# A change to a kernel

A Trainium2 kernel in raw Bass. Each change is traced through the code before it is run; then its result is given, and at the end why.

## The inputs

From the reference program:

~~~python
D_MODEL = 1024
BATCH = 1
SEQ = 512
DEPTH = 2
GRID_W = 64
ROPE_THETA = 10000.0
ATTN_HEADS = 8
ATTN_KV_HEADS = 2
ATTN_HEAD_DIM = 64
ATTN_WIDTH = ATTN_HEADS * ATTN_HEAD_DIM
KV_WIDTH = ATTN_KV_HEADS * ATTN_HEAD_DIM
Q_BLOCK = 128
CONV_CH = D_MODEL - ATTN_WIDTH
CONV_WIDTH = 31
CONV_PAD = CONV_WIDTH // 2
L0_IN = ATTN_WIDTH + 2 * KV_WIDTH + 2 * CONV_CH
RET_HEADS = 4
RET_KEY_DIM = D_MODEL // RET_HEADS
RET_VAL_DIM = 2 * RET_KEY_DIM
RET_QK_WIDTH = RET_HEADS * RET_KEY_DIM
RET_V_WIDTH = RET_HEADS * RET_VAL_DIM
L1_IN = 2 * RET_QK_WIDTH + 2 * RET_V_WIDTH
RET_CHUNK = 128
FFN_HIDDEN = -(-8 * D_MODEL // (3 * 256)) * 256
DEEPNORM_ALPHA = (2 * DEPTH) ** 0.25
DEEPNORM_BETA = (8 * DEPTH) ** -0.25
LN_EPS = 1e-5
RMS_EPS = 1e-6
kernel_name = 'hybrid_attn_conv_retention_encoder'
_drawn_inputs = setup_inputs
def setup_inputs(seed: int = 0) -> dict:
    key = jax.random.key(seed)
    ks = iter(jax.random.split(key, 40))
    def normal(shape, scale):
        return jax.random.normal(next(ks), shape, jnp.float32) * scale
    def gain(n):
        return 1.0 + normal((n,), 0.02)
    base_decay = jnp.asarray(np.log(1.0 - 2.0 ** (-5.0 - np.arange(RET_HEADS))), jnp.float32)
    d = D_MODEL
    inp = {}
    inp['x'] = normal((BATCH, SEQ, d), 1.0)
    inp['l0_w_in'] = normal((d, L0_IN), d ** -0.5)
    inp['l0_q_norm_g'] = gain(ATTN_HEAD_DIM)
    inp['l0_k_norm_g'] = gain(ATTN_HEAD_DIM)
    inp['l0_dw_w'] = normal((CONV_WIDTH, CONV_CH), CONV_WIDTH ** -0.5)
    inp['l0_dw_b'] = normal((CONV_CH,), 0.02)
    inp['l0_conv_norm_g'] = gain(CONV_CH)
    inp['l0_conv_norm_b'] = normal((CONV_CH,), 0.02)
    inp['l0_w_out'] = normal((ATTN_WIDTH + CONV_CH, d), (ATTN_WIDTH + CONV_CH) ** -0.5 * DEEPNORM_BETA)
    inp['l0_ln_mix_g'] = gain(d)
    inp['l0_ln_mix_b'] = normal((d,), 0.02)
    inp['l0_ffn_w_gate'] = normal((d, FFN_HIDDEN), d ** -0.5)
    inp['l0_ffn_w_up'] = normal((d, FFN_HIDDEN), d ** -0.5)
    inp['l0_ffn_w_down'] = normal((FFN_HIDDEN, d), FFN_HIDDEN ** -0.5 * DEEPNORM_BETA)
    inp['l0_ln_ffn_g'] = gain(d)
    inp['l0_ln_ffn_b'] = normal((d,), 0.02)
    inp['l1_w_in'] = normal((d, L1_IN), d ** -0.5)
    inp['l1_log_decay_fwd'] = base_decay * (1.0 + normal((RET_HEADS,), 0.05))
    inp['l1_log_decay_bwd'] = base_decay * (1.0 + normal((RET_HEADS,), 0.05))
    inp['l1_ret_norm_g'] = gain(RET_V_WIDTH)
    inp['l1_w_out'] = normal((RET_V_WIDTH, d), RET_V_WIDTH ** -0.5 * DEEPNORM_BETA)
    inp['l1_ln_mix_g'] = gain(d)
    inp['l1_ln_mix_b'] = normal((d,), 0.02)
    inp['l1_ffn_w_gate'] = normal((d, FFN_HIDDEN), d ** -0.5)
    inp['l1_ffn_w_up'] = normal((d, FFN_HIDDEN), d ** -0.5)
    inp['l1_ffn_w_down'] = normal((FFN_HIDDEN, d), FFN_HIDDEN ** -0.5 * DEEPNORM_BETA)
    inp['l1_ln_ffn_g'] = gain(d)
    inp['l1_ln_ffn_b'] = normal((d,), 0.02)
    return inp
def setup_inputs(seed=0):
    import zlib
    import numpy as np
    out = dict(_drawn_inputs(seed))
    spreads = {}
    factors = {'l0_q_norm_g': 8.0,
     'l0_k_norm_g': 8.0,
     'l0_dw_b': 8.0,
     'l0_conv_norm_g': 8.0,
     'l0_conv_norm_b': 8.0,
     'l1_ret_norm_g': 23.91,
     'l1_ln_mix_g': 2.69,
     'l1_ln_mix_b': 2.761,
     'l1_ln_ffn_g': 7.813,
     'l1_ln_ffn_b': 8.713}
    for name, (base, spread) in spreads.items():
        noise = np.random.default_rng([zlib.crc32(name.encode()), seed]).standard_normal(out[name].shape)
        drawn = base * np.exp(spread * noise) if base else spread * noise
        out[name] = __import__('jax').numpy.asarray(drawn.astype(out[name].dtype))
    for name, factor in factors.items():
        out[name] = (out[name] * factor).astype(out[name].dtype)
    return out
~~~

## The kernel

This version passes the check below. Parts that the changes do not touch are left out, as marked.

~~~python
from contextlib import ExitStack
import numpy as np
import concourse.bass as bass
from concourse import mybir
ALU = mybir.AluOpType
ACT = mybir.ActivationFunctionType
AX = mybir.AxisListType
F32 = mybir.dt.float32
F32R = mybir.dt.float32r
P = 128
SEQ = 512
D = 1024
TT = SEQ // P
KD = D // P
N = 512
# ... lines 16 to 18 left out
ALPHA = 4.0 ** 0.25
LN_EPS, RMS_EPS = 1e-5, 1e-6
GRID_W, THETA = 64, 10000.0
HEADS, KV, HD = 8, 2, 64
CT = 4
TAPS = 31
# ... lines 25 to 33 stand in the diff
C_RET = C_DOWN0 + NH // 2
C_OUT1 = C_RET + 6 * RH
C_FFN1 = C_OUT1 + 8
# ... lines 37 to 39 left out
SIDE_A, SIDE_B = (0, 1, 4, 5), (2, 3, 6, 7)
K_BANKS = (6, 7)
SCORE_BANKS, TURN_BANKS, OUT_BANKS, CONV_BANK, SPARE = (0, 1), (5, 2), (3, 6), 4, 7
# ... lines 43 to 57 stand in the diff
FREE = 4
def build_encoder(nc, ins, out):
    ctx = ExitStack()
    with ctx:
        top = [-(-nc.sbuf_base // 32) * 32]
        def place(name, shape, dt, at=None):
            size = 4 * int(np.prod(shape[1:]))
            offset = top[0] if at is None else at
# ... lines 66 to 78 left out
        tmp = [place(f"tmp{i}", [P, N], F32) for i in range(4)]
        ident = place("ident", [P, P], F32)
# ... lines 81 to 95 left out
        q_ms = place("q_ms", [P, TT, HEADS], F32)
        q_scale = place("q_scale", [P, TT, HEADS], F32)
        k_ms = place("k_ms", [P, TT, KV], F32)
        k_rstd = place("k_rstd", [P, TT, KV], F32)
        row_max = place("row_max", [P, STEPS], F32)
# ... lines 101 to 106 stand in the diff
        KB = 1024
        catT_hi = place("catT_hi", [P, KD, SEQ], F32R, work)
        catT_lo = place("catT_lo", [P, KD, SEQ], F32R, work + 16 * KB)
        q_roped = place("q_roped", [P, TT, HEADS * HD], F32, work)
        k_roped = place("k_roped", [P, TT, KV, 2, HD], F32, work + 8 * KB)
        q_sq = place("q_sq", [P, TT, HEADS * HD], F32, work + 12 * KB)
        k_sq = place("k_sq", [P, TT, KV * HD], F32, work + 20 * KB)
        k_turned = place("k_turned", [P, TT, KV * HD], F32, work + 22 * KB)
# ... lines 115 to 128 left out
        zpad = place("zpad", [P, CT, SEQ + 2 * PAD], F32, work + 80 * KB)
# ... lines 130 to 152 left out
        ps = ctx.enter_context(nc.psum_tensor("ps", [P, 8, N], F32))
# ... lines 154 to 166 left out
        chunk_used = sem("chunk_used")
        part_made = sem("part_made")
# ... lines 169 to 173 left out
        xT_lo_made = sem("xT_lo_made")
# ... lines 175 to 183 left out
        sig_made = sem("sig_made")
        z_made = sem("z_made")
# ... lines 186 to 196 left out
        v_lo_made = sem("v_lo_made")
# ... lines 198 to 200 left out
        k_roped_made = sem("k_roped_made")
        q_sq_made = sem("q_sq_made")
        q_ms_made = sem("q_ms_made")
# ... lines 204 to 206 left out
        q_roped_made = sem("q_roped_made")
        k_in_psum = sem("k_in_psum")
        q_in_psum = sem("q_in_psum")
        kT_hi_made = sem("kT_hi_made")
        kT_lo_made = sem("kT_lo_made")
# ... lines 212 to 249 left out
        g_read = sem("g_read")
        y_made = sem("y_made")
# ... lines 252 to 258 stand in the diff
        PM_OUT1B = PM_OUT1A + 3
        PM_FFN1 = PM_OUT1B + 3
# ... lines 261 to 263 left out
        W0, WO0 = by_row_tile(ins["l0_w_in"]), by_row_tile(ins["l0_w_out"])
# ... lines 265 to 269 left out
        class Chunk:
            def __init__(self, first, turn=0, stride=2):
                self.s = first % 2
                self.first = first
                self.c = first + stride * turn
                self.nth = first // 2 + stride // 2 * turn
                self.lo = self.c + 1 - 2 * sum(first >= seam for seam in SEAMS)
        def wait_split(eng, c):
            for n, seam in enumerate(SEAMS):
                if seam <= c < seam + 2:
                    eng.wait_ge(seam_lo_made, 2 * n + c - seam + 1)
                    return
            eng.wait_ge(lo_made, Chunk(c).lo)
        def load(eng, ch, src, looped=False):
            if looped:
                eng.wait_ge(lo_made, ch.lo - 2)
            elif ch.first >= 2:
                wait_split(eng, ch.first - 2)
            k, n = src.shape[1], src.shape[2]
            eng.dma_start(raw[ch.s][:].rearrange("p (k n) -> p k n", k=k), src)\
               .then_inc(raw_landed[ch.s], 16)
        def make_hi(act, ch):
            act.wait_ge(raw_landed[ch.s], 16 * ch.nth + 16)
            if ch.first >= 2:
                act.wait_ge(chunk_used, ch.c - 1)
            act.activation(w_hi[ch.s][:], raw[ch.s][:], ACT.Copy).then_inc(hi_made, 1)
        def make_lo(eng, ch, made=lo_made):
            eng.wait_ge(hi_made, ch.c + 1)
            eng.tensor_tensor(w_lo[ch.s][:], raw[ch.s][:], f32(w_hi[ch.s][:]), ALU.subtract)\
               .then_inc(made, 1)
        def y_bank(q):
            return SIDE_B[q] if q < 4 else (6, 7, 4, 5)[q % 4]
        block = ctx.enter_context(nc.Block())
        @block.sync
        def _(sp):
            def load_glu(p, part):
                col = A0 + 512 * part + 256 * p
# ... lines 307 to 314 stand in the diff
                             (conv_par[:], ins["conv_par"]),
# ... lines 316 to 326 stand in the diff
                sp.dma_start(ln_gb[:, 0, :], ins[f"{name}_g"].partition_broadcast(P)).then_inc(gb_landed, 16)
                sp.dma_start(ln_gb[:, 1, :], ins[f"{name}_b"].partition_broadcast(P)).then_inc(gb_landed, 16)
            def ffn_loads(layer, c_ffn, c_down):
                for i in range(2):
                    for k, w in enumerate((gate_w[layer], up_w[layer])):
                        load(sp, Chunk(c_ffn + 2 * i + k), w[:, :, i * 256:i * 256 + 256])
                with sp.Fori(2, NH // 2) as i:
                    load(sp, Chunk(c_ffn, i), gate_w[layer][:, :, bass.ds(i * 256, 256)], looped=True)
                    load(sp, Chunk(c_ffn + 1, i), up_w[layer][:, :, bass.ds(i * 256, 256)], looped=True)
                for j in range(NH // 2):
                    if j == 2:
                        sp.wait_ge(x_normed, 8 * (2 * layer + 1))
                        norm_params(2 * layer + 1, f"l{layer}_ln_ffn")
                    load(sp, Chunk(c_down + j), down_w[layer][:, 2 * j:2 * j + 2, :])
            sp.wait_ge(conv_turned, TT)
# ... lines 342 to 345 left out
            sp.wait_ge(x_normed, 8 * 2)
            sp.dma_start(rope1[:], ins["rope1"]).then_inc(rope1_landed, 16)
# ... lines 348 to 354 left out
            for j in range(8):
                if j == 2:
                    sp.wait_ge(rot_made, 4 * RH)
# ... lines 358 to 361 left out
            for t in range(TT):
                for half in range(2):
                    sp.wait_ge(x_normed, 8 * 3 + 2 * t + half + 1)
                    sp.dma_start(out[0, t * P:(t + 1) * P, N * half:N * half + N], x_tok[:, t, N * half:N * half + N])\
                        .then_inc(out_landed, 16)
            sp.wait_ge(out_landed, 16 * 2 * TT)
        @block.gpsimd
        def _(pool):
            own = [0]
            def mine(instruction):
                own[0] += 1
                instruction.then_inc(pool_own, 1)
                pool.wait_ge(pool_own, own[0])
# ... lines 375 to 379 left out
            nc.gpsimd.memset(zpad[:], 0.0).then_inc(consts_made, 1)
# ... lines 381 to 383 left out
            for x in range(2):
                for out_half, (a, b) in enumerate(((0, 1), (1, 0))):
                    for in_half, table in enumerate((a, b)):
                        dims = slice(HD // 2 * in_half, HD // 2 * (in_half + 1))
                        nc.gpsimd.tensor_tensor(rope_gain[:, :, x, out_half, dims], rope0[:, :, table, :],
                                                qk_gain[:, x, dims].unsqueeze(1).broadcast_to([P, TT, HD // 2]), ALU.mult)\
                            .then_inc(rope_gain_made, 1)
            added = [0]
            def add_taps(count):
                for a in range(added[0], min(added[0] + count, ADDED)):
                    own_tile = a < TAPS - 1
                    total = acc[:, 1, :] if own_tile else side_sum[:]
                    pool.wait_ge(part_tapped, a + (2 if own_tile else 3))
                    if a:
# ... lines 398 to 404 stand in the diff
                pool.wait_ge(k_turn_made, 2 * t + 2)
                for copy in range(2):
# ... lines 407 to 418 stand in the diff
                    pool.wait_ge(diag_lo_made, b - 1)
                nc.gpsimd.tensor_tensor(diag[:, b % 2, 0:BATCH, :], ident[:].unsqueeze(1).broadcast_to([P, BATCH, P]),
                                        conv_par[:, 3, first:first + BATCH].unsqueeze(2).broadcast_to([P, BATCH, P]),
# ... lines 422 to 431 stand in the diff
                    nc.gpsimd.tensor_tensor(acc[:, 2, :], acc[:, 2, :], side_sum[:], ALU.add).then_inc(part_added, 1)
                if s % 2 == 0 and b < BATCHES:
# ... lines 434 to 438 left out
                if s >= 8 and s % GROUP == 0:
# ... lines 440 to 444 left out
            def conv_rsqrt(t):
                pool.wait_ge(conv_var, t + 1)
                nc.gpsimd.tensor_tensor(rstd[:, t:t + 1], var_eps[:, t:t + 1], minus_half[:, 0:1], ALU.pow)\
                    .then_inc(conv_rstd, 1)
            def divide_outputs(n):
                t, steps = n // 2, slice(GROUP * n, GROUP * (n + 1))
                pool.wait_ge(o_copied, n + 1)
                if t >= 2 and n % 2 == 0:
                    pool.wait_ge(o_turned, t - 1)
                o = o_tok[:, t % 2, GROUP * HD * (n % 2):GROUP * HD * (n % 2 + 1)].rearrange("p (h d) -> p h d", d=HD)
                mine(nc.gpsimd.tensor_tensor(row_inv[:, steps], row_sum[:, steps], minus_one[:], ALU.pow))
                mine(nc.gpsimd.tensor_tensor(o, o_raw[n % 2][:, :, 0, :], o_raw[n % 2][:, :, 1, :], ALU.add))
                nc.gpsimd.tensor_tensor(o, o, row_inv[:, steps].unsqueeze(2).broadcast_to([P, GROUP, HD]), ALU.mult)\
# ... lines 458 to 465 stand in the diff
                nc.gpsimd.tensor_tensor(rstd[:, t:t + 1], var_eps[:, t:t + 1], minus_half[:, 0:1], ALU.pow)\
                    .then_inc(rstd_made, 1)
            def seam(d, c):
                norm_rstd(d, 0)
                norm_rstd(d, 1)
                make_lo(pool, Chunk(c), seam_lo_made)
                norm_rstd(d, 2)
                make_lo(pool, Chunk(c + 1), seam_lo_made)
# ... lines 474 to 482 left out
            with pool.Fori(0, RH) as h:
# ... lines 484 to 489 left out
                nc.gpsimd.tensor_tensor(mask[:], mask[:], mask_b[:], ALU.add).then_inc(exponent_made, 1)
# ... lines 491 to 499 left out
        def _(act):
# ... lines 501 to 512 left out
            tapped = [0]
            def tap_products(count):
                for n in range(tapped[0], min(tapped[0] + count, TAPS + HANDED)):
                    ct, k = (1, n) if n < TAPS else (2, n - HANDED)
                    tap, z = conv_par[:, ct, k:k + 1], zpad[:, ct, k:k + SEQ]
                    if n == 0:
                        act.wait_ge(par_landed, 16 * 6)
                        act.wait_ge(z_made, 2)
                        nc.scalar.activation(acc[:, 1, :], z, ACT.Identity, scale=tap,
                                             bias=conv_par[:, 1, TAPS:TAPS + 1]).then_inc(part_tapped, 1)
                    elif n == TAPS:
                        nc.scalar.activation(side_sum[:], z, ACT.Copy, scale=tap).then_inc(part_tapped, 1)
                    else:
                        a = n - 1 if n < TAPS else n - 2
                        if a >= 4:
# ... lines 528 to 578 stand in the diff
                nc.scalar.activation(z_hi[:], zpad[:, 3, :], ACT.Copy).then_inc(z_hi_made, 1)
            def attention_step(s):
                if s < STEPS:
                    t, h = s // HEADS, s % HEADS
                    act.wait_ge(max_made, s + 1)
                    if s >= 3:
                        act.wait_ge(prob_turned, s - 2)
                    nc.scalar.activation(tmp[s % 3][:], ps[:, SCORE_BANKS[s % 2], :], ACT.Exp, bias=neg_max[:, s:s + 1],
# ... lines 587 to 594 stand in the diff
                    if u >= 3:
                        act.wait_ge(head_done, u - 2)
# ... lines 597 to 615 left out
            def copy_outputs(n):
                act.wait_ge(head_done, GROUP * (n + 1))
# ... lines 618 to 628 left out
            for ct in range(CT):
                act.wait_ge(conv_back, ct + 1)
                nc.scalar.activation(swished[:, ct, :], ps[:, BACK_BANKS[ct], :], ACT.Silu,
                                     bias=conv_par[:, ct, TAPS + 2:TAPS + 3],
                                     scale=conv_par[:, ct, TAPS + 1:TAPS + 2]).then_inc(silu_made, 1)
                if ct == 0:
                    copy_outputs(STEPS // GROUP - 1)
            for ct in range(CT):
                act.wait_ge(silu_made, ct + 1)
                nc.scalar.activation(catT_hi[:, 4 + ct, :], swished[:, ct, :], ACT.Copy).then_inc(swish_hi_made, 1)
# ... lines 639 to 655 left out
            def swiglu(layer, c_ffn, c_down, pm):
                g0, f0 = NH * layer, (NH + 2) * layer
                with act.Fori(0, NH // 2) as i:
                    for m in range(2):
                        if m == 0:
                            act.wait_ge(part_made, pm + 2 * i + 1)
                        else:
                            make_hi(act, Chunk(c_ffn + 2, i))
                            act.wait_ge(chunk_used, c_ffn + 2 * i + 1)
                        act.wait_ge(up_read, f0 + 2 * i + m + 1)
                        nc.scalar.activation(tmp[m][:], ps[:, m, :], ACT.Silu).then_inc(gate_read, 1)
# ... lines 667 to 683 left out
            def head(h, between=lambda: None):
# ... lines 685 to 694 left out
                for t in range(TT):
                    if t < TT - 1:
                        act.wait_ge(part_made, PM_RET + 8 * h + 2 + t + 1)
                    else:
                        act.wait_ge(chunk_used, C_RET + 6 * h + 4)
                    nc.scalar.activation(rv_hi[:, t, :], ps[:, SIDE_B[t], :], ACT.Copy).then_inc(rv_hi_made, 1)
                make_hi(act, Chunk(C_RET + 5, h, 6))
                for kt in range(TT):
# ... lines 703 to 705 left out
                    nc.scalar.activation(sT_hi[:, kt % 2, :], tmp[kt % 2][:], ACT.Copy).then_inc(sT_hi_made, 1)
                make_hi(act, Chunk(C_RET + 6, h, 6))
                between()
                for t in range(TT):
                    if t < TT - 1:
                        act.wait_ge(part_made, PM_RET + 8 * h + 5 + t + 1)
                    else:
                        act.wait_ge(chunk_used, C_RET + 6 * h + 6)
# ... lines 714 to 717 left out
                    nc.scalar.activation(tmp[2 + t % 2][:], ps[:, SIDE_A[t], :], ACT.Silu).then_inc(g_read, 1)
# ... lines 719 to 735 left out
        def _(dve):
# ... lines 737 to 741 left out
            def mine(instruction, wait=True):
                instruction.then_inc(dve_own, 1)
                own.n += 1
                if wait:
                    dve.wait_ge(dve_own, own.value())
            def xT_tile_lo(stage, t):
                for half in range(2):
# ... lines 749 to 751 left out
                    nc.vector.tensor_tensor(xT_lo[spot], ps[:, t + 4 * half, :].rearrange("p (k c) -> p k c", c=P),
                                            f32(xT_hi[spot]), ALU.subtract).then_inc(xT_lo_made, 1)
            taps = [(0, k) for k in range(TAPS)] + [(2, k) for k in range(TAPS - HANDED)] \
                + [(3, k) for k in range(BATCH * BATCHES, TAPS)]
            tapped = [0]
            def conv(count):
                for ct, k in taps[tapped[0]:tapped[0] + count]:
                    if k == 0:
                        dve.wait_ge(par_landed, 16 * 6)
                        dve.wait_ge(z_made, ct + 1)
                        nc.vector.tensor_scalar(acc[:, ct, :], zpad[:, ct, k:k + SEQ], conv_par[:, ct, k:k + 1],
                                                conv_par[:, ct, TAPS:TAPS + 1], ALU.mult, ALU.add).then_inc(tap_done, 1)
                    else:
                        if (ct, k) == (3, BATCH * BATCHES):
                            dve.wait_ge(conv_copied, 1)
                        dve.wait_ge(tap_done, tapped[0])
                        nc.vector.scalar_tensor_tensor(acc[:, ct, :], zpad[:, ct, k:k + SEQ], conv_par[:, ct, k:k + 1],
                                                       acc[:, ct, :], ALU.mult, ALU.add).then_inc(tap_done, 1)
                    tapped[0] += 1
            for t in range(TT):
# ... lines 772 to 785 stand in the diff
                nc.vector.tensor_tensor(v_parts[:, t, :, 1, :], ps[:, SIDE_B[t], KV * HD:2 * KV * HD].rearrange("p (g d) -> p g d", d=HD),
                                        f32(v_parts[:, t, :, 0, :]), ALU.subtract).then_inc(v_lo_made, 1)
            def rope_tile(t, x, bank, heads, out, made):
                src = ps[:, bank, 0:heads * HD].rearrange("p (h d) -> p h d", d=HD)
                turned_halves = []
                for half in range(2):
                    dst = tmp[half][:, 0:heads * HD].rearrange("p (h d) -> p h d", d=HD)
                    mine(nc.vector.tensor_tensor(dst, src, rope_gain[:, t, x, half, :].unsqueeze(1).broadcast_to([P, heads, HD]),
                                                 ALU.mult), wait=half == 1)
                    turned_halves.append(dst.rearrange("p h (s d) -> p h s d", s=2))
                out = out.rearrange("p (h s d) -> p h s d", s=2, d=HD // 2)
                for half, op in ((0, ALU.subtract), (1, ALU.add)):
                    u = turned_halves[half]
                    nc.vector.tensor_tensor(out[:, :, half, :], u[:, :, 0, :], u[:, :, 1, :], op).then_inc(made, 1)
                dve.wait_ge(made, 2 * t + 2)
            def q_tile_lo(t):
# ... lines 802 to 810 stand in the diff
                mine(nc.vector.tensor_reduce(k_ms[:, t, :], k_sq[:, t, :].rearrange("p (h d) -> p h d", d=HD), AX.X, ALU.add))
                nc.vector.tensor_scalar(k_ms[:, t, :], k_ms[:, t, :], 1.0 / HD, RMS_EPS, ALU.mult, ALU.add)\
# ... lines 813 to 839 stand in the diff
                    dve.wait_ge(q_scale_made, t + 1)
                dve.wait_ge(scores_made, s + 1)
                mine(nc.vector.tensor_reduce(row_max[:, s:s + 1], ps[:, SCORE_BANKS[s % 2], :], AX.X, ALU.max))
                nc.vector.tensor_scalar(neg_max[:, s:s + 1], row_max[:, s:s + 1], q_scale[:, t, h:h + 1], -1.0,
# ... lines 844 to 850 stand in the diff
                if s == 1:
                    dve.wait_ge(z_hi_made, 1)
                    nc.vector.tensor_tensor(z_lo[:], zpad[:, 3, :], f32(z_hi[:]), ALU.subtract).then_inc(z_lo_made, 1)
                u = s - 3
                if 0 <= u < STEPS:
# ... lines 856 to 863 left out
                if s - 1 in CONV_TO_TOKENS:
                    t = CONV_TO_TOKENS.index(s - 1)
                    dve.wait_ge(conv_rstd, t + 1)
                    nc.vector.tensor_scalar(conv_norm[:, t, :], ps[:, CONV_BANK, :], moments[:, t, 0:1], rstd[:, t:t + 1],
                                            ALU.subtract, ALU.mult).then_inc(conv_normed, 1)
                if s in OUT_TO_FEATURES:
                    output_lo(OUT_TO_FEATURES.index(s))
            def variance(t, halves, made, eps):
                for i, x in enumerate(halves):
                    mine(nc.vector.bn_stats(stats[:, t, i, :], x), wait=(i == len(halves) - 1))
# ... lines 874 to 876 left out
                nc.vector.tensor_scalar(var_eps[:, t:t + 1], moments[:, t, 1:2], eps, None, ALU.add).then_inc(made, 1)
# ... lines 878 to 883 left out
            for ct in range(CT):
                dve.wait_ge(swish_hi_made, ct + 1)
# ... lines 886 to 890 left out
            def add_residual(t, half, made=None):
                cols = slice(N * half, N * half + N)
                added = nc.vector.scalar_tensor_tensor(x_tok[:, t, cols], x_tok[:, t, cols], ALPHA, ps[:, t + 4 * half, :],
                                                       ALU.mult, ALU.add, accum_out=x_sum[:, t, half:half + 1])
                if made is not None:
                    added.then_inc(made, 1)
                else:
                    mine(added, wait=(half == 1))
            def layer_norm(d, tile_sums, halves=(0, 1), turn=True):
                def centre(t):
# ... lines 901 to 906 left out
                    nc.vector.tensor_scalar(minus_mean[:, t:t + 1], *sums, -D ** -1.5, ALU.add, ALU.mult).then_inc(mean_made, 1)
# ... lines 908 to 912 left out
                    for half in range(2):
                        cols = slice(N * half, N * half + N)
                        mine(nc.vector.scalar_tensor_tensor(ps[:, t + 4 * half, :], x_tok[:, t, cols], x_mean[:, t:t + 1],
                                                            ln_gb[:, 0, cols], ALU.subtract, ALU.mult), wait=(half == 1))
                def scale(t):
                    dve.wait_ge(rstd_made, 4 * d + t + 1)
                    for half in range(2):
                        cols = slice(N * half, N * half + N)
                        nc.vector.scalar_tensor_tensor(x_tok[:, t, cols], ps[:, t + 4 * half, :], rstd[:, t:t + 1],
                                                       ln_gb[:, 1, cols], ALU.mult, ALU.add).then_inc(x_normed, 1)
# ... lines 923 to 966 left out
            def head(h, between=lambda: None):
# ... lines 968 to 1009 left out
                for t in range(TT):
                    dve.wait_ge(o_rstd, 4 * h + t + 1)
                    nc.vector.tensor_scalar(y_tok[:, bass.ds(h * TT * RV + t * RV, RV)], ps[:, SIDE_B[t], :], moments[:, t, 0:1],
                                            rstd[:, t:t + 1], ALU.subtract, ALU.mult).then_inc(o_normed, 1)
                make_lo(dve, Chunk(C_RET + 6, h, 6))
                between()
                for t in range(TT):
# ... lines 1017 to 1019 left out
                    nc.vector.tensor_tensor(y, y, tmp[2 + t % 2][:], ALU.mult).then_inc(y_made, 1)
# ... lines 1021 to 1043 left out
        def _(pe):
# ... lines 1045 to 1057 left out
            def feature_tiles(ch, banks, bank_free, tokens=slice(0, SEQ), final=True):
                hi, lo = weights(ch, KD)
                for m in range(2):
                    bank_free(m)
                    cols = slice(m * P, (m + 1) * P)
                    for k in range(KD):
                        last = product(ps[:, banks[m], tokens], (hi[:, k, cols], lo[:, k, cols]),
                                       (xT_hi[:, k, tokens], xT_lo[:, k, tokens]), k == 0, k == KD - 1)
                    if final:
                        last.then_inc(chunk_used if m else part_made, 1)
            def first_tiles(stage, chunks, split, bank_free, turns=lambda t: None):
                def before(half, j, m):
                    if half == 0:
                        bank_free(j, m)
                        if m == 1:
                            turns(2 + j)
                for half in range(2):
                    pe.wait_ge(xT_lo_made, 8 * stage + 4 * half + 4)
                    for j, ch in enumerate(chunks):
                        if half == 0:
                            split(j)
                        feature_tiles(ch, SIDE_A[2 * j:2 * j + 2], lambda m, j=j: before(half, j, m),
                                      slice(half * SEQ // 2, (half + 1) * SEQ // 2), half == 1)
            def token_tiles(chunks, banks, rows, cols, bank_free, after_first=lambda: None):
# ... lines 1082 to 1097 stand in the diff
            LAST_TAIL = ((0, 0), (0, 1), (1, 0), (1, 1), (0, 2), (1, 2), (0, 3), (1, 3))
            TAIL = ((0, 0), (0, 1), (1, 0), (0, 2), (1, 1), (0, 3), (1, 2), (1, 3))
            def out_projection(c, n, sT, ready, stage, order, before_tiles):
                def part(ch, k, row, t):
# ... lines 1102 to 1109 left out
                for j in range(n - 2):
# ... lines 1111 to 1123 left out
                    last.then_inc(chunk_used, 1)
                for j, t in LAST_TAIL if stage is None else TAIL:
# ... lines 1126 to 1131 left out
                    if t == TT - 1:
                        last.then_inc(chunk_used, 1)
                    elif j:
                        last.then_inc(part_made, 1)
# ... lines 1136 to 1143 left out
            pe.wait_ge(pool_own, 2)
            def turn_when_landed(t):
# ... lines 1146 to 1163 stand in the diff
                    last = nc.tensor.transpose(ps[:, SIDE_A[t], j * P:(j + 1) * P], q_roped[:, t, j * P:(j + 1) * P], ident[:])
                last.then_inc(q_in_psum, 1)
            def scores(s):
                t, h = s // HEADS, s % HEADS
                if s < 2:
                    pe.wait_ge(qT_lo_made, s + 1)
                else:
                    pe.wait_ge(exp_made, s - 1)
# ... lines 1172 to 1185 stand in the diff
                u = s - 2
                if 0 <= u < STEPS:
# ... lines 1188 to 1190 left out
                    if u == 1:
                        pe.wait_ge(z_made, 4)
# ... lines 1193 to 1235 left out
                if s == CONV_TO_FEATURES:
                    pe.wait_ge(conv_normed, TT)
                    pe.wait_ge(exp_made, STEPS)
# ... lines 1239 to 1369 left out
def kernel(**inputs):
# ... lines 1371 to 1384 left out
    for name, a in arrays.items():
        feed[f"in_{name}"] = _np.ascontiguousarray(a)
        ins[name] = nc.dram_tensor(f"in_{name}", a.shape, _mybir.dt.from_np(a.dtype), kind="ExternalInput").ap()
# ... lines 1388 to 1391 left out
~~~

## The check

Each version is built for the chip and then run in the instruction-level simulator with its race detector on. The run must end, and the outputs must be finite and agree with the reference within bounds. A version can fail by a data race, a semaphore race, a deadlock, NaN or inf, wrong values, a read of memory that it has not written, or a refusal by the build. The simulator fills memory that was never written with NaN and refuses most reads of bytes that still belong to an earlier tile.

## Change 1, to the kernel above

~~~diff
--- before.py
+++ after.py
@@ -25,9 +25,9 @@
 PAD = TAPS // 2
 RH, RK, RV = 4, 256, 512
 SPAN = 2 * SEQ - P
-C_GLU = (0, 5)
-C_KV = 2
-C_Q = 3
+C_KV = 0
+C_Q = 1
+C_GLU = (3, 5)
 C_OUT0 = 7
 C_FFN0 = 11
 C_DOWN0 = C_FFN0 + NH
@@ -43,15 +43,15 @@
 BACK_BANKS = (0, 1, 4, 7)
 BATCH = 4
 BATCHES = 7
-HANDED = 10
+HANDED = 16
 STEPS = HEADS * TT
 GROUP = 4
 OUT_TO_FEATURES = (14, 22, 30)
-CONV_TO_TOKENS = (23, 25, 27, 29)
-CONV_TO_FEATURES = STEPS
+CONV_TO_TOKENS = (27, 29, 31, 33)
+CONV_TO_FEATURES = STEPS + 3
 LAST_STEP = STEPS + 4
 OUT0_SPLIT_STEPS = (8, 16)
-SIDE_SUM_STEP = 21
+SIDE_SUM_STEP = 25
 OWN_PER_HEAD = 16
 DVE_TAPS = 2 * TAPS - HANDED + TAPS - BATCH * BATCHES
 ADDED = TAPS - 1 + HANDED - 1
@@ -101,6 +101,7 @@
         neg_max = place("neg_max", [P, STEPS], F32)
         row_sum = place("row_sum", [P, STEPS], F32)
         row_inv = place("row_inv", [P, STEPS], F32)
+        top[0] = -(-top[0] // P) * P
         work = top[0]
         hT_hi = place("hT_hi", [P, NH, SEQ], F32R, work)
         hT_lo = place("hT_lo", [P, NH, SEQ], F32R, work + NH * SEQ * 4)
@@ -252,7 +253,7 @@
         y_turned = sem("y_turned")
         yT_hi_made = sem("yT_hi_made")
         yT_lo_made = sem("yT_lo_made")
-        PM_GLU, PM_KV, PM_Q, PM_OUT0, PM_FFN0 = (0, 8), 2, 5, 10, 13
+        PM_KV, PM_Q, PM_GLU, PM_OUT0, PM_FFN0 = 0, 3, (6, 8), 10, 13
         PM_DOWN0 = PM_FFN0 + NH
         PM_RET = PM_DOWN0 + 3
         PM_OUT1A = PM_RET + RH * (2 + 3 + 3)
@@ -307,8 +308,9 @@
                 load(sp, Chunk(C_GLU[p] + part), W0[:, :, col:col + 256])
             for t in range(TT):
                 sp.dma_start(x_tok[:, t, :], ins["x"][0, t * P:(t + 1) * P, :]).then_inc(x_landed[t], 16)
-                if t % 2:
-                    load_glu(0, t // 2)
+                if t == 1:
+                    load(sp, Chunk(C_KV), W0[:, :, 512:768])
+            load(sp, Chunk(C_Q), W0[:, 0:4, 0:512])
             for dst, src in ((qk_gain[:, 0, :], ins["l0_q_norm_g"].partition_broadcast(P)),
                              (qk_gain[:, 1, :], ins["l0_k_norm_g"].partition_broadcast(P)),
                              (rope0[:], ins["rope0"]),
@@ -316,11 +318,10 @@
                              (decay[:], ins["decay"].partition_broadcast(P)),
                              (ret_gain[:], ins["ret_gain"])):
                 sp.dma_start(dst, src).then_inc(par_landed, 16)
-            load(sp, Chunk(C_KV), W0[:, :, 512:768])
-            for j in range(2):
-                load(sp, Chunk(C_Q + j), W0[:, 4 * j:4 * j + 4, 0:512])
-            for part in range(2):
-                load_glu(1, part)
+            load(sp, Chunk(C_Q + 1), W0[:, 4:8, 0:512])
+            for p in range(2):
+                for part in range(2):
+                    load_glu(p, part)
             for j in range(4):
                 load(sp, Chunk(C_OUT0 + j), WO0[:, 2 * j:2 * j + 2, :])
             def norm_params(d, name):
@@ -398,7 +399,6 @@
                         pool.wait_ge(part_added, a)
                     nc.gpsimd.tensor_tensor(total, total, tap_part[:, a % 4, :], ALU.add).then_inc(part_added, 1)
                     added[0] += 1
-            add_taps(6)
             for t in range(TT):
                 pool.wait_ge(k_ms_made, t + 1)
                 mine(nc.gpsimd.tensor_tensor(k_rstd[:, t, :], k_ms[:, t, :], minus_half[:, 0:KV], ALU.pow))
@@ -407,12 +407,10 @@
                     nc.gpsimd.tensor_tensor(k_roped[:, t, :, copy, :], k_turned[:, t, :].rearrange("p (h d) -> p h d", d=HD),
                                             k_rstd[:, t, :].unsqueeze(2).broadcast_to([P, KV, HD]), ALU.mult)\
                         .then_inc(k_roped_made, 1)
-            add_taps(20)
             for t in range(TT):
                 pool.wait_ge(q_ms_made, t + 1)
                 nc.gpsimd.tensor_tensor(q_scale[:, t, :], q_ms[:, t, :], minus_half[:, 0:HEADS], ALU.pow)\
                     .then_inc(q_scale_made, 1)
-            add_taps(TAPS - 1 - added[0])
             def diagonals(b):
                 first = BATCH * b
                 if b >= 2:
@@ -422,10 +420,10 @@
                                         ALU.mult).then_inc(diag_made, 1)
             for b in range(2):
                 diagonals(b)
+            add_taps(18)
             def attention_step(s):
                 b = s // 2
-                if s % 2:
-                    add_taps(1)
+                add_taps(1 + (s % 4 == 1))
                 if s == SIDE_SUM_STEP:
                     pool.wait_ge(tap_done, 2 * TAPS - HANDED)
                     pool.wait_ge(part_added, ADDED)
@@ -458,8 +456,9 @@
                     .then_inc(o_divided, 1)
             for s in range(STEPS):
                 attention_step(s)
-            for n in (STEPS // GROUP - 2, STEPS // GROUP - 1):
-                divide_outputs(n)
+            divide_outputs(STEPS // GROUP - 2)
+            conv_rsqrt(TT - 1)
+            divide_outputs(STEPS // GROUP - 1)
             def norm_rstd(d, t):
                 pool.wait_ge(var_made, 4 * d + t + 1)
                 mine(nc.gpsimd.tensor_scalar(var_eps[:, t:t + 1], var_eps[:, t:t + 1], LN_EPS, None, ALU.add))
@@ -528,51 +527,46 @@
                             act.wait_ge(part_added, a - 3)
                         nc.scalar.activation(tap_part[:, a % 4, :], z, ACT.Copy, scale=tap).then_inc(part_tapped, 1)
                     tapped[0] += 1
-            def glu_sigmoids(p):
-                for m in range(2):
-                    ct = 2 * p + m
-                    if p == 0:
-                        make_hi(act, Chunk(C_KV + m))
-                    if m == 0:
-                        act.wait_ge(part_made, PM_GLU[p] + 2)
-                    else:
-                        act.wait_ge(chunk_used, C_GLU[p] + 2)
-                    nc.scalar.activation(tmp[3 - m][:], ps[:, (SIDE_B if p else SIDE_A)[2 + m], :], ACT.Sigmoid)\
-                        .then_inc(sig_made, 1)
+            def glu_sigmoid(ct):
+                p, m = ct // 2, ct % 2
+                if m == 0:
+                    act.wait_ge(part_made, PM_GLU[p] + 2)
+                else:
+                    act.wait_ge(chunk_used, C_GLU[p] + 2)
+                nc.scalar.activation(tmp[3 - m][:], ps[:, SIDE_B[2 + m], :], ACT.Sigmoid).then_inc(sig_made, 1)
             def q_tile_hi(t):
                 act.wait_ge(q_in_psum, t + 1)
                 nc.scalar.activation(qT_hi[:, t, :, :], ps[:, SIDE_A[t], :].rearrange("p (j c) -> p j c", c=P), ACT.Copy)\
                     .then_inc(qT_hi_made, 1)
-            glu_sigmoids(0)
-            tap_products(7)
-            make_hi(act, Chunk(C_Q + 1))
             for t in range(TT):
                 act.wait_ge(part_made, PM_KV + t + 1) if t < TT - 1 else act.wait_ge(chunk_used, C_KV + 1)
                 nc.scalar.activation(k_sq[:, t, :], ps[:, SIDE_B[t], 0:KV * HD], ACT.Square).then_inc(k_sq_made, 1)
                 nc.scalar.activation(v_parts[:, t, :, 0, :], ps[:, SIDE_B[t], KV * HD:2 * KV * HD].rearrange("p (g d) -> p g d", d=HD),
                                      ACT.Copy).then_inc(v_hi_made, 1)
-            tap_products(6)
-            make_hi(act, Chunk(C_GLU[1]))
+            make_hi(act, Chunk(C_Q + 1))
+            make_hi(act, Chunk(C_GLU[0]))
+            for t in range(TT):
+                act.wait_ge(part_made, PM_Q + t + 1) if t < TT - 1 else act.wait_ge(chunk_used, C_Q + 2)
+                nc.scalar.activation(q_sq[:, t, :], ps[:, SIDE_A[t], :], ACT.Square).then_inc(q_sq_made, 1)
+            make_hi(act, Chunk(C_GLU[0] + 1))
             act.wait_ge(consts_made, 4)
             for g in range(KV):
                 act.wait_ge(k_in_psum, g + 1)
                 for side in range(2):
                     rows = slice(HD * side, HD * side + HD)
                     nc.scalar.activation(kT_hi[rows, g, side, :], ps[rows, K_BANKS[g], :], ACT.Copy).then_inc(kT_hi_made, 1)
-            tap_products(6)
-            for t in range(TT):
-                act.wait_ge(part_made, PM_Q + t + 1) if t < TT - 1 else act.wait_ge(chunk_used, C_Q + 2)
-                nc.scalar.activation(q_sq[:, t, :], ps[:, SIDE_A[t], :], ACT.Square).then_inc(q_sq_made, 1)
-                if t == 0:
-                    make_hi(act, Chunk(C_GLU[1] + 1))
-            tap_products(3)
-            tap_products(5)
+            make_hi(act, Chunk(C_GLU[1]))
             for t in range(2):
                 q_tile_hi(t)
-            tap_products(TAPS - tapped[0])
+            glu_sigmoid(0)
             for t in range(2, TT):
                 q_tile_hi(t)
-            glu_sigmoids(1)
+            make_hi(act, Chunk(C_GLU[1] + 1))
+            glu_sigmoid(1)
+            tap_products(16)
+            glu_sigmoid(2)
+            tap_products(4)
+            glu_sigmoid(3)
             act.preload_act_table(ACT.Exp)
             def z_tile_hi():
                 act.wait_ge(z_made, 4)
@@ -587,8 +581,7 @@
                                          scale=q_scale[:, t, h:h + 1], accum_out=row_sum[:, s:s + 1]).then_inc(exp_made, 1)
                 if s == 0:
                     z_tile_hi()
-                if s % 2 == 0:
-                    tap_products(1)
+                tap_products(1 + (s % 4 == 0))
                 u = s - 2
                 if 0 <= u < STEPS:
                     act.wait_ge(prob_turned, u + 1)
@@ -772,14 +765,10 @@
                 xT_tile_lo(0, t)
                 if t % 2:
                     make_lo(dve, Chunk(t // 2))
-            def glu_products(p):
-                for m in range(2):
-                    ct = 2 * p + m
-                    if p == 0:
-                        make_lo(dve, Chunk(C_KV + m))
-                    dve.wait_ge(sig_made, ct + 1)
-                    nc.vector.tensor_tensor(zpad[:, ct, PAD:PAD + SEQ], tmp[3 - m][:], ps[:, (SIDE_B if p else SIDE_A)[m], :],
-                                            ALU.mult).then_inc(z_made, 1)
+            def glu_product(ct):
+                dve.wait_ge(sig_made, ct + 1)
+                nc.vector.tensor_tensor(zpad[:, ct, PAD:PAD + SEQ], tmp[3 - ct % 2][:], ps[:, SIDE_B[ct % 2], :],
+                                        ALU.mult).then_inc(z_made, 1)
             dve.wait_ge(consts_made, 2)
             def v_tile_lo(t):
                 dve.wait_ge(v_hi_made, t + 1)
@@ -802,9 +791,6 @@
                 dve.wait_ge(qT_hi_made, t + 1)
                 nc.vector.tensor_tensor(qT_lo[:, t, :, :], ps[:, SIDE_A[t], :].rearrange("p (j c) -> p j c", c=P),
                                         f32(qT_hi[:, t, :, :]), ALU.subtract).then_inc(qT_lo_made, 1)
-            glu_products(0)
-            conv(10)
-            make_lo(dve, Chunk(C_Q + 1))
             dve.wait_ge(rope_gain_made, 8)
             for t in range(TT):
                 dve.wait_ge(k_sq_made, t + 1)
@@ -813,27 +799,35 @@
                     .then_inc(k_ms_made, 1)
                 v_tile_lo(t)
                 rope_tile(t, 1, SIDE_B[t], KV, k_turned[:, t, :], k_turn_made)
-            conv(4)
-            make_lo(dve, Chunk(C_GLU[1]))
+            make_lo(dve, Chunk(C_Q + 1))
+            make_lo(dve, Chunk(C_GLU[0]))
+            def q_tile_rope(t):
+                dve.wait_ge(q_sq_made, t + 1)
+                rope_tile(t, 0, SIDE_A[t], HEADS, q_roped[:, t, :], q_roped_made)
+                mine(nc.vector.tensor_reduce(q_ms[:, t, :], q_sq[:, t, :].rearrange("p (h d) -> p h d", d=HD), AX.X, ALU.add))
+                nc.vector.tensor_scalar(q_ms[:, t, :], q_ms[:, t, :], HD * RMS_EPS, None, ALU.add).then_inc(q_ms_made, 1)
+            for t in range(TT):
+                q_tile_rope(t)
+                if t == 1:
+                    make_lo(dve, Chunk(C_GLU[0] + 1))
             for g in range(KV):
                 for side in range(2):
                     rows = slice(HD * side, HD * side + HD)
                     dve.wait_ge(kT_hi_made, 2 * g + side + 1)
                     nc.vector.tensor_tensor(kT_lo[rows, g, side, :], ps[rows, K_BANKS[g], :], f32(kT_hi[rows, g, side, :]),
                                             ALU.subtract).then_inc(kT_lo_made, 1)
-            conv(7)
-            for t in range(TT):
-                dve.wait_ge(q_sq_made, t + 1)
-                rope_tile(t, 0, SIDE_A[t], HEADS, q_roped[:, t, :], q_roped_made)
-                mine(nc.vector.tensor_reduce(q_ms[:, t, :], q_sq[:, t, :].rearrange("p (h d) -> p h d", d=HD), AX.X, ALU.add))
-                nc.vector.tensor_scalar(q_ms[:, t, :], q_ms[:, t, :], HD * RMS_EPS, None, ALU.add).then_inc(q_ms_made, 1)
-                if t == 0:
-                    make_lo(dve, Chunk(C_GLU[1] + 1))
+            make_lo(dve, Chunk(C_GLU[1]))
             q_tile_lo(0)
             q_tile_lo(1)
-            conv(4)
+            glu_product(0)
             q_tile_lo(2)
             q_tile_lo(3)
+            conv(1)
+            make_lo(dve, Chunk(C_GLU[1] + 1))
+            glu_product(1)
+            conv(9)
+            glu_product(2)
+            conv(2)
             def row_maximum(s):
                 t, h = s // HEADS, s % HEADS
                 if h == 0:
@@ -844,7 +838,7 @@
                                         ALU.mult, ALU.mult).then_inc(max_made, 1)
             row_maximum(0)
             row_maximum(1)
-            glu_products(1)
+            glu_product(3)
             def attention_step(s):
                 if 2 <= s < STEPS:
                     row_maximum(s)
@@ -1082,16 +1076,16 @@
                 for j, ch in enumerate(chunks):
                     pe.wait_ge(lo_made, ch.lo)
                     hi, lo = weights(ch, rows)
-                    for k in range(rows):
-                        for t in range(TT):
-                            if j == 0 and k == 0:
-                                bank_free(t)
+                    for t in range(TT):
+                        if j == 0:
+                            bank_free(t)
+                        for k in range(rows):
                             row, tok = rows * j + k, slice(t * P, (t + 1) * P)
                             end = j == len(chunks) - 1 and k == rows - 1
                             last = product(ps[:, banks[t], 0:cols], (xT_hi[:, row, tok], xT_lo[:, row, tok]),
                                            (hi[:, k, :], lo[:, k, :]), row == 0, end)
-                            if end and t < TT - 1:
-                                last.then_inc(part_made, 1)
+                        if end and t < TT - 1:
+                            last.then_inc(part_made, 1)
                     last.then_inc(chunk_used, 1)
                     if j == 0:
                         after_first()
@@ -1146,18 +1140,16 @@
                 turn(0, t, lambda half: pe.wait_ge(x_landed[t], 16) if half == 0 else None)
             for t in range(TT):
                 turn_when_landed(t)
-            first_tiles(0, [Chunk(0), Chunk(1)], lambda j: wait_split(pe, j), lambda j, m: None)
+            pe.wait_ge(xT_lo_made, 2 * TT)
             token_tiles([Chunk(C_KV)], SIDE_B, KD, 256, lambda t: None)
-            def k_transposes():
-                pe.wait_ge(k_roped_made, 2 * TT)
-                pe.wait_ge(v_lo_made, TT)
-                for g in range(KV):
-                    for t in range(TT):
-                        last = nc.tensor.transpose(ps[:, K_BANKS[g], t * P:(t + 1) * P],
-                                                   k_roped[:, t, g].rearrange("p c d -> p (c d)"), ident[:])
-                    last.then_inc(k_in_psum, 1)
-            token_tiles([Chunk(C_Q), Chunk(C_Q + 1)], SIDE_A, 4, N, lambda t: pe.wait_ge(z_made, 2) if t == 0 else None,
-                        k_transposes)
+            token_tiles([Chunk(C_Q), Chunk(C_Q + 1)], SIDE_A, 4, N, lambda t: None)
+            pe.wait_ge(k_roped_made, 2 * TT)
+            pe.wait_ge(v_lo_made, TT)
+            for g in range(KV):
+                for t in range(TT):
+                    last = nc.tensor.transpose(ps[:, K_BANKS[g], t * P:(t + 1) * P],
+                                               k_roped[:, t, g].rearrange("p c d -> p (c d)"), ident[:])
+                last.then_inc(k_in_psum, 1)
             def q_transposes(t):
                 pe.wait_ge(q_roped_made, 2 * t + 2)
                 for j in range(4):
@@ -1172,14 +1164,16 @@
                 q = tuple(x[:, t, h // 2, :] for x in (qT_hi, qT_lo))
                 k = tuple(x[:, h // (HEADS // KV), h % 2, :] for x in (kT_hi, kT_lo))
                 product(ps[:, SCORE_BANKS[s % 2], :], q, k, True, True).then_inc(scores_made, 1)
-            wait_split(pe, C_GLU[1])
-            feature_tiles(Chunk(C_GLU[1]), SIDE_B[0:2], lambda m: None)
+            def glu_tiles(part, banks, between):
+                wait_split(pe, part)
+                feature_tiles(Chunk(part), banks, between)
+            glu_tiles(C_GLU[0], SIDE_B[0:2], lambda m: None)
+            pe.wait_ge(kT_lo_made, 4)
             for t in range(2):
                 q_transposes(t)
-            wait_split(pe, C_GLU[1] + 1)
-            feature_tiles(Chunk(C_GLU[1] + 1), SIDE_B[2:4],
-                          lambda m: [step(i) for step, i in ((q_transposes, 2), (q_transposes, 3), (scores, 0), (scores, 1))] if m
-                          else pe.wait_ge(kT_lo_made, 4))
+            glu_tiles(C_GLU[0] + 1, SIDE_B[2:4], lambda m: [q_transposes(t) for t in (2, 3)] if m else None)
+            glu_tiles(C_GLU[1], SIDE_B[0:2], lambda m: pe.wait_ge(z_made, m + 1))
+            glu_tiles(C_GLU[1] + 1, SIDE_B[2:4], lambda m: [scores(i) for i in (0, 1)] if m else None)
             def attention_step(s):
                 if 2 <= s < STEPS:
                     scores(s)
~~~

### Trace

1. Hunks in order.
- Constants: KV is chunk 0, Q 1-2, GLU 3-6. HANDED 16, CONV_TO_TOKENS (27,29,31,33), CONV_TO_FEATURES 35, SIDE_SUM_STEP 25.
- `top[0]` is rounded to 128 before `work`.
- PM_KV 0, PM_Q 3, PM_GLU (6, 8).
- SP: load order KV, Q, params, Q+1, four GLU chunks.
- Pool: early add_taps removed, diagonals first, then add_taps(18), then 1 or 2 per step; conv_rsqrt(3) added after the loop.
- ACT: glu_sigmoid(ct) always on SIDE_B; make_hi calls and tap_products moved.
- DVE: glu_product(ct), make_lo, conv and q rope moved.
- PE: token_tiles loops t outside k; first_tiles(0) is replaced; K transposes, GLU, Q transposes and scores are resequenced.

2. Counts. KV gives 3 `part_made` and 1 `chunk_used`. Q gives 3 and 2, so 6 and 3. Each GLU chunk gives one of each, so 10 and 7. PM_OUT0 = 10 and C_OUT0 = 7 agree. Sigmoids wait for 8 / 5 and 10 / 7: chunk 4 m=0, chunk 4 end, chunk 6 m=0, chunk 6 end. These match.

3. token_tiles. For j=0 of Q, `end` is False on every t, so no `part_made`; `chunk_used` goes to 2. For j=1 `end` is True after k=3, and t=0,1,2 increment, 4..6. Start is `row == 0`, once per bank, and each bank holds one open group. KV: rows 8, 256 columns, 8 x 256 = 2048; Q is 4 x 512 = 2048. Both fit `raw`.

4. Does KV overwrite turned x? Turns fill banks t and t+4. `pe.wait_ge(xT_lo_made, 2 * TT)` asks for 8, and xT_tile_lo increments twice per t, so 8 means every subtraction has read its bank. `f32(xT_hi[spot])` is an input there, so the high part is complete too.

5. Weight slots. make_hi(2) waits raw 32 and chunk_used 1; hi(3) waits 2; hi(4) 3; hi(5) 4; hi(6) 5. Each value is the end of the previous user of the slot, as `chunk_used, ch.c - 1` says. Loads wait lo of c-2. lo_made runs 1..7 in DVE order 0,1,2,3,4,5,6, which matches the printed calls.

6. Can the four streams block each other?
- PE: KV, Q, K transposes, chunk 3, kT_lo 4, q turns 0-1, chunk 4 with turns 2-3, chunk 5, chunk 6 with scores 0-1.
- ACT: k_sq/v_hi, hi 2, hi 3, q_sq, hi 4, kT_hi, hi 5, q hi 0-1, sig 0, q hi 2-3, hi 6, sig 1, 16 taps, sig 2, 4 taps, sig 3.
- DVE: k rope, lo 2, lo 3, rope q0-1, lo 4, rope q2-3, kT_lo, lo 5, q lo 0-1, product 0, q lo 2-3, conv 1, lo 6, product 1, conv 9, product 2, conv 2, maxima, product 3.
- hi 3 needs the first Q chunk, which needs only lo 2 counts. q_sq needs lo 2's chunk, made just before. kT_hi needs k_roped, from Pool after k_ms and k_turn. hi 5 needs chunk 3, whose lo 3 precedes. lo 5 needs hi 5. Sig 0 needs chunk 4 m=0, whose lo is before kT_lo. Chunk 5 needs z_made 1 and 2; product 1 needs lo 6 first, which needs hi 6 (chunk_used 5). Every arrow points backwards.

7. PSUM reuse. Chunk 3 writes banks 2,3, last read by K/V work; `k_roped_made, 2 * TT` and `v_lo_made, TT` precede. K transposes write 6,7 after the same waits. Chunk 4 writes 6,7 after `pe.wait_ge(kT_lo_made, 4)`. Chunk 5 writes bank 2 after z_made 1 and bank 3 after z_made 2. Chunk 6 rewrites 6,7: sigmoids 0 and 1 finished before products 0 and 1, already awaited. Q turns write SIDE_A[t] after q_roped, itself after q_sq. Scores 0 and 1 wait qT_lo 1 and 2 for banks 0 and 1. Bank 2 as a turn bank has `pe.wait_ge(z_made, 4)` at u == 1.

8. tmp reuse. Sigmoid 2 overwrites tmp[3], read by product 0. Its wait, part_made 10, follows chunk 5's z_made waits, so product 0 is complete. Sigmoid 3 on tmp[2] follows z_made 2 likewise. Exp at s=2 writes tmp[2], after ACT passed `z_made, 4` in z_tile_hi. Rope's tmp[0], tmp[1] close with `dve.wait_ge(made, 2 * t + 2)`.

9. Tap ring before attention. ACT issues 20 products, n=19, a=18, waiting part_added 15; Pool's 18 adds need part_tapped up to 19. Both are available. n=0 waits z_made 2. Pool reaches the adds after q_ms 4 and two diagonals, neither of which needs taps.

10. Tap ring in attention. ACT totals: s=0 22, s=3 25, s=8 32, s=12 37, s=20 47. Pool: s=0 19, s=1 21, s=3 23, s=11 33, s=20 44, s=21 45 = ADDED. At s=12 ACT's n=36, a=34 waits 31; Pool already has 33. Pool's a=33 waits 36, given at ACT step 12. Earlier code had the same look-ahead (a=35 waiting 38, also step 12), so the unseen diagonal consumers gain no new dependence there. At n=31 the side sum starts with k=15, and DVE stops at 14, as `TAPS - HANDED` gives. zpad tile 2 is ready by z_made 4.

11. Do the diagonals now overtake readers? They once followed 30 adds. Placement of `diag` is left out. Whether it shares the q_roped/k_roped region is not shown.

12. DVE taps: DVE_TAPS = 46 + 3 = 49, 12 issued early, 37 left, against 55 - 25 = 30 before. The per-step conv calls are left out. The old 30 had to fit before step 23; a rate of 1.5 gives 20 steps then and 25 now, agreeing with SIDE_SUM_STEP 21 and 25. A rate under about 1.32 would leave DVE blocked at 27. Unresolved by the print.

13. Conv tail. DVE norms tile 3 at s=34, below 36. Pool's loop ends at 31, so tile 3 needs the added `conv_rsqrt(TT - 1)`. It stands before divide_outputs(7), whose o_copied 8 comes after conv_back 1, so no cycle. The in-loop call for t=2 is unseen; a call keyed to s=31 fits. PE's step 35 waits `conv_normed, TT` and `exp_made, STEPS` before banks 0,1,4 are written.

14. Space: the rounding adds at most 96 bytes from a 32-byte multiple; the total cannot be formed.

15. Weighing: printed counts, banks and slots all close. The riskiest new access is chunk 5 and 6 rewriting SIDE_B under the GLU readers, closed by `lambda m: pe.wait_ge(z_made, m + 1)`. The remaining doubt is the unseen DVE tap rate (deadlock) and an unseen overlay (race). A pass is forecast.

Verdict before the run: it passes the check (chance of passing: 80 in 100).

### Result

The version passed the check.

## Why change 1 passed

A near version deadlocked:

~~~text
DeadlockException: Deadlock detected!
simulate(): machine quiescent with 26 timeline(s) still parked — deadlock:
  core 0 I-1211: parked on SemWait { wait: SyncWait { sync_type: semaphore, id: 178, ant_name: Some("conv_back"), wait_mode: sem_ge_imm, wait_value: Some(1), wait_reg: None }, receive_overhead_ns: 8 }
  core 0 I-201: parked on SemWait { wait: SyncWait { sync_type: semaphore, id: 111, ant_name: Some("lo_made"), wait_mode: sem_ge_imm, wait_value: Some(8), wait_reg: None }, receive_overhead_ns: 0 }
[cut]
~~~

From that version to this one:

~~~diff
--- before.py
+++ after.py
@@ -457,6 +457,7 @@
             for s in range(STEPS):
                 attention_step(s)
-            for n in (STEPS // GROUP - 2, STEPS // GROUP - 1):
-                divide_outputs(n)
+            divide_outputs(STEPS // GROUP - 2)
+            conv_rsqrt(TT - 1)
+            divide_outputs(STEPS // GROUP - 1)
             def norm_rstd(d, t):
                 pool.wait_ge(var_made, 4 * d + t + 1)
~~~

The place most likely to break is the end of the convolution tail. The change moves `CONV_TO_TOKENS` to (27, 29, 31, 33), while Pool's `for s in range(STEPS)` stops at 31. The fourth tile's variance therefore comes after Pool's last attention step, and no call inside the loop can be keyed to 33. The line that supplies its rstd is the added `conv_rsqrt(TT - 1)`. It stands before `divide_outputs(STEPS // GROUP - 1)`, whose `o_copied` 8 comes from ACT's `copy_outputs(STEPS // GROUP - 1)`, which itself runs only after `conv_back` 1.

The near version lacks that line. DVE at s = 34 then waits for `conv_rstd` 4, `conv_normed` stays at 3, and PE at step 35 stays on `pe.wait_ge(conv_normed, TT)`. `conv_back` never rises. The message shows I-1211 parked on `conv_back` 1, which is ACT's wait for ct = 0, and Pool's last division is likely stuck behind it. The parked DVE and PE waits are likely among the cut entries. The `lo_made` 8 wait of I-201 is not pinned by the printed code.

The deciding rule comes from the code: a semaphore wait needs an increment that is issued, and not behind an instruction that depends on that wait. The message confirms the blocked end of the chain.

On a chip. No chip run of this version is shown, and a pass in the simulator leaves that open.

The trace in hindsight. The forecast was right. Step 13 decided it: it found that tile 3 needs `conv_rsqrt(TT - 1)` after the loop and before the last division. Step 10 has one false claim, "Earlier code had the same look-ahead". The old Pool added a=35 in its step 11 (30 + 6 = 36 adds) and waited for product 38 from ACT's step 12, one step ahead. The new Pool adds a=33 in its own step 12 and waits for 36, also from ACT's step 12, so nothing is ahead. Steps 11, 12 and 13 rested partly on left-out lines: the place of `diag`, the DVE tap rate and the in-loop call for t=2. The pass settles these for this simulator run.

To carry over. When a pipeline's step numbers are moved later, check for each engine that its loop still reaches the last one. If a call is placed after the loop instead, check that it comes before any wait that depends on its result.
